# A change to a kernel

A Trainium2 kernel in Tile. Each change is traced through the code before it is run; then its result is given, and at the end why.

## The inputs

From the reference program:

~~~python
D_MODEL = 1024
BATCH = 1
SEQ = 4096
DEPTH = 1
HEAD_DIM = 64
MIX_WIDTH = D_MODEL
ATTN_WIDTH = MIX_WIDTH // 2
ATTN_Q_HEADS = ATTN_WIDTH // HEAD_DIM
ATTN_KV_HEADS = 2
KV_WIDTH = ATTN_KV_HEADS * HEAD_DIM
WINDOW = 128
ATTN_BLOCK = 128
RWKV_WIDTH = MIX_WIDTH // 4
RWKV_HEADS = RWKV_WIDTH // HEAD_DIM
DECAY_LORA = 64
ICLR_LORA = 64
RWKV_LN_EPS = 64e-5
GLA_VAL_WIDTH = MIX_WIDTH // 4
GLA_HEADS = 4
GLA_VAL_DIM = GLA_VAL_WIDTH // GLA_HEADS
GLA_KEY_WIDTH = GLA_VAL_WIDTH // 2
GLA_KEY_DIM = GLA_KEY_WIDTH // GLA_HEADS
GLA_GATE_LORA = 16
GLA_GATE_NORMALIZER = 16.0
GLA_CHUNK = 64
IN_SPLITS = (ATTN_WIDTH, KV_WIDTH, KV_WIDTH, ATTN_WIDTH,
             3 * RWKV_WIDTH, RWKV_WIDTH,
             GLA_KEY_WIDTH, GLA_KEY_WIDTH, GLA_VAL_WIDTH, GLA_VAL_WIDTH)
IN_WIDTH = 2 * ATTN_WIDTH + 2 * KV_WIDTH + 4 * RWKV_WIDTH + 2 * GLA_KEY_WIDTH + 2 * GLA_VAL_WIDTH
NORM_EPS = 1e-6
kernel_name = "hybrid_swa_rwkv7_gla_parallel_heads"
~~~

The reference program's inputs, by name, type and shape:

~~~text
x: float32 [1, 4096, 1024]
c: float32 [1, 1024]
ada_w: float32 [1, 1024, 3072]
ada_b: float32 [1, 3072]
norm_pre: float32 [1, 1024]
norm_post: float32 [1, 1024]
w_in: float32 [1, 1024, 3072]
w_out: float32 [1, 1024, 1024]
attn_sinks: float32 [1, 8]
rwkv_mu_rkv: float32 [1, 768]
rwkv_mu_w: float32 [1, 1024]
rwkv_mu_a: float32 [1, 1024]
rwkv_w0: float32 [1, 256]
rwkv_w1: float32 [1, 1024, 64]
rwkv_w2: float32 [1, 64, 256]
rwkv_a0: float32 [1, 256]
rwkv_a1: float32 [1, 1024, 64]
rwkv_a2: float32 [1, 64, 256]
rwkv_k_k: float32 [1, 256]
rwkv_k_a: float32 [1, 256]
rwkv_r_k: float32 [1, 4, 64]
rwkv_ln_w: float32 [1, 256]
rwkv_ln_b: float32 [1, 256]
gla_gk1: float32 [1, 1024, 16]
gla_gk2: float32 [1, 16, 128]
gla_gk_b: float32 [1, 128]
gla_norm_w: float32 [1, 64]
~~~

## The kernel

This version passes the check below. Parts that the changes do not touch are left out, as marked.

~~~python
import itertools
import math
from contextlib import ExitStack
import numpy as np
import concourse.bass as bass
import concourse.tile as tile
from concourse import mybir
from concourse._compat import with_exitstack
F16 = mybir.dt.float16
F32 = mybir.dt.float32
BF16 = mybir.dt.bfloat16
I32 = mybir.dt.int32
AF = mybir.ActivationFunctionType
ALU = mybir.AluOpType
AX = mybir.AxisListType
PSUM = bass.MemoryType.PSUM
DRAM = bass.MemoryType.DRAM
P = 128
D = 1024
T = 4096
NT = 256
NS = T // NT
KD = D // P
HD = 64
EM05 = math.exp(-0.5)
LN2 = math.log(2.0)
GATE_LIMIT = 30.0
HOP, VL, AL, PL = 0.4, 0.2, 0.2, 0.06
EXP_TABLE, LN_TABLE = 1, 2
LIFT = {}
LAG = {"l": 150}
URGENT = 150
TILING_WAIT = 0.6
LANES = ((0.06, 1.04e-3, VL), (0.02, 1.0e-3, AL), (0.1, 2.3e-3, 0.0), (0.0, 1e-3 / 2.4, PL), (0.05, 0.0, 2.0))
SIZE = {F16: 2, BF16: 2, F32: 4, I32: 4}
ENGINES = ("PE", "DVE", "Activation", "Pool", "SP")
HOP_FROM = {"PE": 0.037, "DVE": 0.034, "Activation": 0.034, "Pool": 0.06, "SP": 0.6}
HOP_INTO = {"PE": 0.02, "Pool": 0.04, "SP": 0.03}
class Pool:
    def __init__(self, pool, bufs, held):
        self.pool, self.bufs, self.held = pool, bufs, held
    def tile(self, shape, dt, bufs=None, **kw):
        t = self.pool.tile(shape, dt, **kw) if bufs is None else self.pool.tile(shape, dt, bufs=bufs, **kw)
        self.held[t.tensor.name] = self.bufs if bufs is None else bufs
        return t
class Step:
    __slots__ = ("ins", "eng", "occ", "lat", "table", "array", "bytes", "half", "rank", "needs", "turn", "start", "end", "then", "joint")
class Order:
    def __init__(self, tc):
        self.tc, self.held, self.masks, self.lag, self.urgent, self.joint = tc, {}, {}, 0, 0, 0
        self.behind = None
        self.steps = []
        self.wrote, self.read, self.users, self.slots, self.known = {}, {}, {}, {}, set()
    def pool(self, pool, bufs=1):
        return Pool(pool, bufs, self.held)
# ... lines 56 to 75 left out
    def note(self, eng, name, outs, ins, func, r):
        st = Step()
        st.ins, st.eng, st.table, st.array, st.bytes, st.then = r.ins, str(eng.engine).split(".")[-1], None, None, 0, []
        st.joint = self.joint
        st.half, st.rank = None, len(self.steps) + self.lag
# ... lines 81 to 97 left out
        elif e == "SP":
            st.bytes = math.prod(ins[0].shape) * SIZE[ins[0].dtype]
            kb = st.bytes / 1024
            st.occ = 0.47
            st.lat = next((t for k, t in ((8, 1.9), (32, 2.0), (128, 2.3), (256, 2.6), (512, 3.5)) if kb <= k), 4.8)
        elif e == "Activation":
            st.occ = (0.05 if on_psum else 0.093) + 0.093 * (len(ins) - 1) + 0.832e-3 * n
# ... lines 105 to 134 left out
        k, st.needs, st.turn = len(self.steps), {}, []
# ... lines 136 to 138 left out
        tiles = {a.tensor.name: a.tensor for a in [*outs, *ins]}
        if e == "SP" and self.behind is not None:
            st.turn.append(self.behind)
        def need(j, data=False):
            st.needs[j] = st.needs.get(j, False) or data
        for t, tensor in tiles.items():
# ... lines 145 to 159 left out
        def meet(a, b):
            return a[1] < b[2] and b[1] < a[2] and (a[3] is None or a[3] & b[3])
        def covered(a, b):
            return b[1] <= a[1] and a[2] <= b[2] and (a[3] is None or not a[3] & ~b[3])
        for a in in_r:
            for w, j in self.wrote.get(a[0], ()):
                if meet(a, w):
                    need(j, True)
        for a in out_r:
            if a[3] is not None:
                for old in (self.wrote, self.read):
                    for w, j in old.get(a[0], ()):
                        if meet(a, w):
                            need(j)
                    old[a[0]] = [(w, j) for w, j in old.get(a[0], ()) if not covered(w, a)]
            self.wrote.setdefault(a[0], []).append((a, k))
        for a in in_r:
# ... lines 177 to 181 left out
    def forget(self):
        self.steps = []
        for table in (self.wrote, self.read, self.users):
            table.clear()
    def pin(self):
# ... lines 187 to 189 left out
        for k, st in enumerate(steps):
# ... lines 191 to 196 left out
        for k, st in enumerate(steps):
# ... lines 198 to 201 left out
        for k, st in enumerate(steps):
            if head[k] == k and not left[k]:
                ready[st.eng][k] = 0.0
        free = dict.fromkeys(ENGINES, 0.0)
        cells, mode, table, pipe, half = [0.0] * 16, None, None, 0.0, {}
        last, count = {}, 0
        while count < len(steps):
# ... lines 209 to 218 left out
            for k in bursts.get(k, [k]):
# ... lines 220 to 229 left out
                else:
                    if st.half is not None:
                        was, half[e] = half.get(e, st.half), st.half
                        if was[0] != st.half[0] or None not in (was[1], st.half[1]) and was[1] != st.half[1]:
                            t = max(t, free[e] + 0.115)
                    if st.table is not None and st.table != table:
                        t, table = max(t, free[e] + 1.28), st.table
                    free[e], st.end = t + st.occ, t + st.lat
                    if st.bytes:
                        pipe = max(pipe, t + 1.7) + st.bytes / 310e3
                        st.end = max(st.end, pipe)
                st.start = t
                if e in last:
                    self.tc.add_manual_dep(
                        st.ins, last[e], mybir.DependencyInfo(mybir.DependencyClass.NoSync, mybir.DependencyReason.DATA))
                last[e], count = st.ins.name, count + 1
                for q in st.then:
# ... lines 247 to 249 left out
                    if k in to.needs and e != to.eng:
                        at = max(at, st.end + HOP_FROM[e] + HOP_INTO.get(to.eng, 0.0))
                    elif k in to.needs and (e == "SP" or e != "PE" and to.needs[k]):
                        at = max(at, st.end + (0.05 if e == "SP" else 0.03))
# ... lines 254 to 257 left out
class Model:
    def __init__(self, tc):
        self.tc, self.lift, self.stage, self.order = tc, 0, None, Order(tc)
        self.wrote, self.read, self.banks = {}, {}, {}
        self.now = self.pipe = 0.0
        self.shared = True
        self.gate, self.at = None, 0
    def time(self, ap):
        return self.wrote.get(ap.tensor.name, (0.0, None))[0] + HOP
    def bank(self, tag):
        return max(self.read.get(self.banks.get(tag, [""])[0], {}).values(), default=0.0) + HOP
    def take(self, tag, bufs, name):
        held = self.banks.setdefault(tag, [])
        if len(held) == bufs:
            self.read[name] = dict(self.read.get(held.pop(0), {}))
        held.append(name)
class Lane:
    def __init__(self, model, eng, fixed, rate, late, serial=False):
        self.model, self.eng, self.fixed, self.rate, self.late, self.clock, self.table = model, eng, fixed, rate, late, 0.0, 0
        self.serial, self.busy = serial, []
    def __getattr__(self, name):
        f = getattr(self.eng, name)
        def call(*args, **kw):
# ... lines 281 to 283 left out
            self.model.tc.cur_priority += lift
            aps = [a for a in (*args, *kw.values()) if isinstance(a, bass.AP)]
            outs = [aps[0].tensor.name] + ([kw["accum_out"].tensor.name] if kw.get("accum_out") is not None else [])
            accum = kw.get("accum_out")
            self.model.order.behind = self.model.gate if self.model.stage in ("c", "g") else None
            self.model.order.lag = LAG.get(self.model.stage, 0) - self.model.order.urgent
            self.model.order.note(self.eng, name, aps[:1] + ([] if accum is None else [accum]),
                                  [a for a in aps[1:] if a is not accum], next((a for a in args if isinstance(a, AF)), None), r)
            m, t = self.model, self.clock if self.serial else self.model.now
            for o in [a.tensor.name for a in aps[1:]] + outs:
                w, by = m.wrote.get(o, (0.0, self))
                t = t if by is self else max(t, w + HOP)
            for o in outs:
                t = max([t] + [v + HOP for by, v in m.read.get(o, {}).items() if by is not self])
            n = max(math.prod(a.shape[1:]) for a in aps[:2]) if name != "matmul" else math.prod(aps[0].shape[1:])
            if name in ("matmul", "transpose") and self.rate < 0.5e-3:
                n = math.prod(aps[0].shape[1:]) * (4 if aps[1].dtype == F32 else 1) * (1 if aps[0].shape[0] > 64 else 0.55)
            load = 0.0
            if name == "activation" and aps is not None:
                func = [a for a in args if isinstance(a, AF)][0]
                table = LN_TABLE if func == AF.Ln else EXP_TABLE if func in (AF.Exp, AF.Tanh) else self.table
# ... lines 305 to 325 left out
            for o in outs:
                m.wrote[o] = (end, self)
            for a in aps[1:]:
                m.read.setdefault(a.tensor.name, {})[self] = end
            return r
        return call
VC = {}
# ... lines 333 to 337 left out
NVC = _o
@with_exitstack
def hybrid_kernel(ctx, tc, x, xc, rows, ada1, adaw, w1, wl, w2, wo, cst, abias, out):
    nc = tc.nc
    model = Model(tc)
    V = Lane(model, nc.vector, *LANES[0])
    S = Lane(model, nc.scalar, *LANES[1])
    G = Lane(model, nc.gpsimd, *LANES[2])
    PE = Lane(model, nc.tensor, *LANES[3], serial=True)
    SP = Lane(model, nc.sync, *LANES[4])
    def pool_of(at, name, bufs=1, **kw):
        return model.order.pool(at.enter_context(tc.tile_pool(name=name, bufs=bufs, **kw)), bufs)
    cp = pool_of(ctx, "const", 1)
    dp = pool_of(ctx, "dram", 1, space=DRAM)
    st = pool_of(ctx, "small", 3)
    first = cp.tile([P, 2 * P + NVC], F32, name="first")
    SP.dma_start(first, cst[:, 0 : 2 * P + NVC])
    ident, ones, vt = first[:, 0:P], first[:, P : 2 * P], first[:, 2 * P :]
    def vcol(name, j=None):
        a, b = VC[name]
        return vt[:, a:b] if j is None else vt[:, a + j : a + j + 1]
    expo = cp.tile([P, 8], F32, name="expo")
    V.memset(expo, -0.5)
    def rsqrt(y, v, n):
        G.tensor_tensor(y, v, expo[:, :n], op=ALU.pow)
    def pow2(sc, inv, ss):
        e = st.tile([P, 1], I32, tag="p2e", name="p2e")
        V.tensor_single_scalar(e, ss.bitcast(I32), 23, op=ALU.logical_shift_right)
        V.tensor_single_scalar(e, e, 1, op=ALU.add)
        V.tensor_single_scalar(e, e, 1, op=ALU.logical_shift_right)
        e2 = st.tile([P, 1], I32, tag="p2f", name="p2f")
        V.tensor_scalar(e2, e, -1, 204, op0=ALU.mult, op1=ALU.add)
        V.tensor_single_scalar(sc.bitcast(I32), e2, 23, op=ALU.logical_shift_left)
        V.tensor_single_scalar(e, e, 50, op=ALU.add)
        V.tensor_single_scalar(inv.bitcast(I32), e, 23, op=ALU.logical_shift_left)
    hscr = dp.tile([NS, P, 2 * KD * NT], F16, name="hscr")
    gscr = dp.tile([1, D], F32, name="gscr")
    wscr = dp.tile([7, P, 2, KD * 256], F16, name="wscr")
    woscr = dp.tile([7, P, KD // 2, 4, 2, P], F16, name="woscr")
    mscr = dp.tile([NS, P, 4 * NT], F32, name="mscr")
    vscr = dp.tile([NS, NT, P], F32, name="vscr")
    gs = cp.tile([P, KD], F32, name="gs")
    sh = cp.tile([P, KD], F32, name="sh")
    hscale = cp.tile([P, 1], F32, name="hscale")
    hinv = cp.tile([P, 1], F32, name="hinv")
    scol = cp.tile([P, KD], F32, name="scol")
    def load_w(hi, lo, inv, s32, src=None, gen=None, sp=None):
# ... lines 385 to 388 left out
        ss = st.tile([P, 1], F32, tag="wss", name="wss")
        S.activation(hi, s32, AF.Square, accum_out=ss)
        sp = mt("wssp") if sp is None else sp
        PE.matmul(sp[:, 0:1], ones, ss, start=True, stop=True)
        tot = st.tile([P, 1], F32, tag="wtot", name="wtot")
        V.tensor_copy(tot, sp[:, 0:1])
        sc = st.tile([P, 1], F32, tag="wsc", name="wsc")
        pow2(sc, inv, tot)
        S.activation(hi, s32, AF.Identity, scale=sc)
        V.scalar_tensor_tensor(lo, s32, sc, hi, op0=ALU.mult, op1=ALU.subtract)
    ps = pool_of(ctx, "ps", 1, space=PSUM)
    def pst(tag, name, bufs=1):
        bufs = 2 if tag == "pj" else bufs
        t = ps.tile([P, 512], F32, tag=tag, name=name, bufs=bufs)
        model.take(tag, bufs, t.tensor.name)
        return t
    def pjt(name):
        return pst("pj", name, 2)
    def mt(name):
        return pst("m", name)
    def mq(name):
        return pst("mq", name)
    wa = pool_of(ctx, "wa", 1)
    sp_ = pool_of(ctx, "shared", 1)
    def t_hT(name="hT"):
        return sp_.tile([P, 2, KD, NT], F16, tag="hT", name=name, bufs=2)
    def t_x(name="xt"):
        return sp_.tile([P, 2, D], F32, tag="xt", name=name, bufs=1)
    def t_A(shape, name, dt=F32):
        return sp_.tile(shape, dt, tag="AT", name=name, bufs=2)
    def wslot(name):
        return wa.tile([P, KD, 256], F16, tag="w", name=name, bufs=10)
    def run(steps):
        for _ in steps:
            pass
    def proj(po, W, c0, cw, hT):
        whi, wlo = W[0], W[1]
        n = 0
        for k in range(KD):
            for a, b in ((whi, 0), (whi, 1), (wlo, 0)):
                PE.matmul(po, a[:, k, c0 : c0 + cw], hT[:, b, k, :], start=(n == 0), stop=(n == 3 * KD - 1))
                n += 1
            yield
    def proj_tok(po, W, c0, cw, hT, t0):
        whi, wlo = W[0], W[1]
        n = 0
        for k in range(KD):
            for a, b in ((whi, 0), (wlo, 0), (whi, 1)):
                PE.matmul(po, hT[:, b, k, t0 : t0 + P], a[:, k, c0 : c0 + cw], start=(n == 0), stop=(n == 3 * KD - 1))
                n += 1
            yield
    E = [dict() for _ in range(NS)]
    burst = itertools.count(1)
    def joint(on=True):
        model.order.joint = next(burst) if on else 0
    live = []
    done = set()
    def streams(*lst):
        for rank, name, gen, i in lst:
            live.append([rank, i if i is not None else 0, name, gen(i), (), 0.0, ()])
    def emit():
        while live:
            live.sort(key=lambda s: s[:2])
            best = None
            for s in live:
                if any(k[1] >= 0 and k not in done for k in s[4]):
                    continue
                t = max([s[5]] + [model.bank(b) for b in s[6]])
                if best is None or t < when:
                    best, when = s, t
                if t <= PE.clock:
                    break
            assert best is not None, [(s[2], s[1], s[4]) for s in live]
            PE.clock = max(PE.clock, when)
            model.now = PE.clock
            model.lift, model.stage, model.at = LIFT.get(best[2], 0), best[2], best[1]
            need = next(best[3], done)
            if need is done:
                done.add((best[2], best[1]))
                live.remove(best)
                continue
            need = () if need is None else need if isinstance(need, list) else [need]
            best[4] = [k for k in need if isinstance(k, tuple)]
            best[5] = max([PE.clock if not need else 0.0] + [model.time(t) for t in need if isinstance(t, bass.AP)])
            best[6] = [k for k in need if isinstance(k, str)]
    def w1src(n):
        return w1[:, n * 2048 : min((n + 1) * 2048, w1.shape[1])].rearrange("p (k c) -> p k c", k=KD)
    th = st.tile([P, KD], F32, tag="cth", name="cth")
# ... lines 477 to 479 left out
    def gla_values(hT, W, vg, a, pv):
        if W["gv"][0].shape[-1] == 272:
            yield from proj_tok(pv[:, :272], W["gv"], 0, 272, hT, a * P)
        else:
            yield from proj_tok(pv[:, :256], W["gv"], 0, 256, hT, a * P)
            yield from proj_tok(pv[:, 256:272], W["gk1"], 0, 16, hT, a * P)
        S.activation(vg[:, a, 0:256], pv[:, :256], AF.Identity, scale=W["gv"][2])
        S.activation(vg[:, a, 256:272], pv[:, 256:272], AF.Identity, scale=W["gk1"][2])
# ... lines 488 to 502 left out
    def gla_norm(osb, osq):
        S.activation(osq, osb, AF.Square)
        og = st.tile([P, 8], F32, tag="og", name="og")
        V.tensor_reduce(og, osq.rearrange("p a (h n) -> p (a h) n", n=HD), axis=AX.X, op=ALU.add)
        V.tensor_scalar(og, og, 1.0 / HD, 1e-5, op0=ALU.mult, op1=ALU.add)
        orr = st.tile([P, 8], F32, tag="orr", name="orr")
        rsqrt(orr, og, 8)
        o3 = osb.rearrange("p a (h n) -> p (a h) n", n=HD)
        V.tensor_tensor(o3, o3, orr.rearrange("p (g o) -> p g o", o=1).to_broadcast([P, 8, HD]), op=ALU.mult)
    def gla_mix(osb, dst, ot):
        for a in range(2):
            for b in range(2):
                PE.transpose(ot[:, b * NT + a * P : b * NT + (a + 1) * P], osb[:, a, b * P : (b + 1) * P], ident)
        S.activation(dst.rearrange("p b n -> p (b n)"), ot, AF.Identity, scale=vcol("gnw"))
    w_inv = [cp.tile([P, 1], F32, name=f"winv{n}") for n in range(8)]
    wo_ss = cp.tile([P, 2 * KD], F32, name="wo_ss")
    wo_sc = cp.tile([P, 1], F32, name="wo_sc")
    g_h = [cp.tile([P, 1], F32, name=f"gh{n}") for n in range(4)]
    lsc = cp.tile([P, 8], F32, name="lsc")
    fneg = cp.tile([P, 8], F32, name="fneg")
    fiv = cp.tile([P, 8], F32, name="fiv")
    k_sc = cp.tile([P, 2], F32, name="k_sc")
    kq_s = cp.tile([P, 1], F32, name="kq_s")
    kept = cp.tile([P, 392], F32, name="kept")
    bdm, gk2s, sinks = kept[:, 0:256], kept[0:17, 256:384], kept[:, 384:392]
    with ExitStack() as p1:
# ... lines 529 to 534 left out
        class pp:
            @staticmethod
            def tile(shape, dt, name):
                return wk1["early" if name in soon else "lasts" if name in late else "middle"].tile(shape, dt, name=name)
        def wt(shape, name, bufs=1, dt=F32, tag=None):
            tag = tag or name
            return wk1[tag].tile(shape, dt, tag=tag, name=name, bufs=bufs)
        def b2(shape, name, dt=F32):
            return wt(shape, name, 3, dt, "b2")
        def b1(shape, name, dt=F32):
            return wt(shape, name, 3, dt, "b1")
        def cs2(shape, name, dt=F32):
            return wt(shape, name, 2, dt, "c2")
        def cs1(shape, name, dt=F32):
            return wt(shape, name, 4, dt, "c1")
        def cs3(shape, name, dt=F32):
            return wt(shape, name, 2, dt, "c3")
        RING = ("RA", "UV", "KB", "RA", "AT", "AT", "AT", "AT")
        stc = itertools.count()
        atq = []
        def half_tile(tag=None):
            tag = tag or RING[next(stc) % len(RING)]
            if tag == "AT":
                if not atq:
                    t = t_A([P, 2, 1024], "stg")
                    atq.extend(t[:, a, :] for a in range(2))
                t = atq.pop(0)
            else:
                t = wt([P, 1024], "stg" + tag, 2 if tag in ("RA", "UV") else 1, tag=tag)
            return t
        tables = pp.tile([P, 771], F32, name="tables")
        masks = pp.tile([P, 3 * P + 32], F32, name="masks")
        w2s, a2s, w0s = tables[0:HD, 0:256], tables[:, 0:256], tables[0:HD, 256:512]
        CT, CTG = tables[:, 512:642], tables[:, 642:771]
        rmask, gmask, tdelta, tmask = [masks[:, n * P : min((n + 1) * P, 3 * P + 32)] for n in range(4)]
        def load_constants():
            at = 2 * P + NVC
            for t in (tables, masks, kept):
                SP.dma_start(t, cst[:, at : at + t.shape[-1]])
                at += t.shape[-1]
        def load_tokens(i, a):
            xh = wt([P, D], "xh", 1)
            SP.dma_start(xh, x[i * NT + a * P : i * NT + (a + 1) * P, :])
            E[i]["xh"] = xh
        def load_channels(i):
            xt = E[i]["xt"] = t_x().rearrange("p a d -> p (a d)").rearrange("p (k t) -> p k t", k=KD)
            SP.dma_start(xt, xc[i])
        scolb = pp.tile([P, KD, 32], F32, name="scolb")
        V.tensor_copy(scolb, scol.rearrange("p (k o) -> p k o", o=1).to_broadcast([P, KD, 32]))
        Wt = {}
        gvh = wk1["gvh"].tile([P, KD, 272], F16, name="gvh")
        gvl = wk1["gvl"].tile([P, KD, 272], F16, name="gvl")
        for name in ("gv", "gk1", "L", "k", "r", "v", "gqk"):
            inv = cp.tile([P, 1], F32, name="iv" + name)
            Wt[name] = (gvh, gvl, inv) if name in ("gv", "gk1") else (wslot(name + "h"), wslot(name + "l"), inv)
        def w_pieces(n):
            r = []
            for h in range(2):
                t = half_tile()
                SP.dma_start(t, w1[:, n * 2048 + h * 1024 : n * 2048 + (h + 1) * 1024])
                r.append((slice(4 * h, 4 * h + 4), t.rearrange("p (k c) -> p k c", k=4)))
            return r
        def split_w(name, pieces, cols=slice(0, 256), plain=False):
            hi, lo, inv = Wt[name][0][:, :, cols], Wt[name][1][:, :, cols], Wt[name][2]
            ss = st.tile([P, 2], F32, tag="wss2", name="wss2")
# ... lines 600 to 606 left out
            tot = st.tile([P, 1], F32, tag="wtot", name="wtot")
            V.tensor_reduce(tot, sp[:, 0:m], axis=AX.X, op=ALU.add)
            sc = st.tile([P, 1], F32, tag="wsc", name="wsc")
# ... lines 610 to 614 left out
        def finish_w(name):
            inv = Wt[name][2]
            V.tensor_scalar(inv, inv, hinv, None, op0=ALU.mult)
            if name in "rkv":
                n = "rkv".index(name)
                js = slice(2 * n, 2 * n + 2)
                V.tensor_scalar(mu_s[:, js], vcol("mu")[:, js], inv, None, op0=ALU.mult)
                V.tensor_scalar(mu_c[:, js], mu_c[:, js], inv, None, op0=ALU.mult)
            elif name == "gqk":
                V.tensor_single_scalar(gq_s, inv, 32.0 ** -0.5, op=ALU.mult)
            done.add(("W" + name, 0))
        gq_s = cp.tile([P, 1], F32, name="gq_s")
        mu_s = pp.tile([P, 6], F32, name="mu_s")
        mu_c = pp.tile([P, 6], F32, name="mu_c")
# ... lines 629 to 636 left out
        def early():
            yield from split_w("gv", gvp)
            yield from split_w("gk1", [(slice(0, KD), gks)], slice(256, 272))
            L32 = [(slice(4 * h, 4 * h + 4), half_tile(("BK", "UV")[h]).rearrange("p (k c) -> p k c", k=4)) for h in range(2)]
            for ks, t in L32:
                for k in range(4):
                    V.tensor_scalar(t[:, k, 128:192], wlt[:, ks.start + k, 0:64], vcol("muw", ks.start + k), None, op0=ALU.mult)
                    V.tensor_scalar(t[:, k, 192:256], wlt[:, ks.start + k, 64:128], vcol("mua", ks.start + k), None, op0=ALU.mult)
                V.tensor_sub(t[:, :, 0:128], wlt[:, ks, :], t[:, :, 128:256])
                yield
            yield from split_w("L", L32)
        adp = pst("at", "adp")
        for n in range(2 * KD):
            k, half = n // 2, n % 2
            aw = wa.tile([P, 1024], F32, tag="w", name="aw", bufs=10) if n < KD else half_tile()
# ... lines 652 to 662 left out
        def columns(j):
            return adt[:, :, j : j + 2, 0].rearrange("p c j -> p j c")
# ... lines 665 to 667 left out
        hs = st.tile([P, 4], F32, tag="hs", name="hs")
        junk8 = st.tile([P, KD], F32, tag="junk8", name="junk8")
# ... lines 670 to 682 left out
        def stage_l(_):
            for name, p in late:
                yield from split_w(name, p)
                finish_w(name)
        lnb8 = pp.tile([P, 1], F32, name="lnb8")
        V.memset(lnb8, 8.0 * LN2)
        a0h = pp.tile([P, 2], F32, name="a0h")
        V.tensor_single_scalar(a0h, vcol("a0"), 0.5, op=ALU.mult)
        kkh = pp.tile([P, 2], F32, name="kkh")
        V.tensor_single_scalar(kkh, vcol("kk"), 0.5, op=ALU.mult)
        kah = pp.tile([P, 2], F32, name="kah")
        V.tensor_single_scalar(kah, vcol("ka"), 0.5, op=ALU.mult)
        kam = pp.tile([P, 2], F32, name="kam")
        V.tensor_scalar(kam, vcol("ka"), -0.5, 1.0, op0=ALU.mult, op1=ALU.add)
        lnx = pp.tile([P, 4], F32, name="lnx")
# ... lines 698 to 701 left out
        Sst = [pp.tile([P, 2, HD], F32, name=f"Sst{j}") for j in range(2)]
        Gst = [pp.tile([P, 256], F32, name=f"Gst{j}") for j in range(2)]
        Gpk = [pp.tile([P, HD], F32, name=f"Gpk{j}") for j in range(2)]
# ... lines 705 to 707 left out
        uw = pp.tile([HD, NT], F32, name="uw")
        w0p = [pp.tile([HD, 256], BF16, name=f"w0p{j}") for j in range(2)]
        one16 = pp.tile([HD, HD], BF16, name="one16")
# ... lines 711 to 717 left out
        tfs = [pp.tile([P, 8, HD], F32, name=f"tf{j}") for j in range(2)]
        for j in range(2):
            G.memset(tfs[j], 0.0)
        td = pp.tile([P, 8, 32], F32, name="td")
        G.memset(td, 0.0)
        gmax = cp.tile([P, 1], F32, name="gmax")
        G.memset(gmax, 0.0)
        def piece(src, at):
            s32 = wt([P, 512], "cs", 2)
            SP.dma_start(s32, src[:, at : at + 512])
            return s32
        def split_tile():
            return wt([P, 4, 2, P], "ch", 2, F16)
        def square(s32, to, cols=None):
            z = split_tile().rearrange("p c h n -> p (c h n)")
            if cols is None:
                S.activation(z[:, 0:512], s32, AF.Square, accum_out=to)
            else:
                S.activation(z[:, 0 : 2 * cols].rearrange("p (a n) -> p a n", a=2),
                             s32.rearrange("p (a n) -> p a n", a=2)[:, :, 0:cols], AF.Square, accum_out=to)
        def total(ss, sc, inv):
            sst = st.tile([P, 1], F32, tag="wss", name="wss")
            V.tensor_reduce(sst, ss, axis=AX.X, op=ALU.add)
            yield [sst, "mq"]
            sp = mq("wssp")
            PE.matmul(sp[:, 0:1], ones, sst, start=True, stop=True)
            tot = st.tile([P, 1], F32, tag="wtot", name="wtot")
            V.tensor_copy(tot, sp[:, 0:1])
            pow2(sc, inv, tot)
        def wo_squares(h):
            for j in range(8 * h, 8 * h + 8):
                s32 = piece(wo, j * 512)
                yield [s32]
                square(s32, wo_ss[:, j : j + 1])
            if h:
                yield from total(wo_ss, wo_sc, w_inv[7])
# ... lines 754 to 761 left out
            def parts(t, p, m):
                t = t.rearrange("p h n -> p (h n)") if m == 2 else t
                t = t.rearrange("p (c n) -> p c n", n=P)
                z = split_tile()[:, 0 : 2 * m]
                S.activation(z[:, :, 0, :], t, AF.Identity, scale=wo_sc)
                V.scalar_tensor_tensor(z[:, :, 1, :], t, wo_sc, z[:, :, 0, :], op0=ALU.mult, op1=ALU.subtract)
                for n in range(m):
                    to = woscr[p + n, :, k, 2 * c : 2 * c + 2]
                    SP.dma_start(to.rearrange("p c h n -> p c (h n)"), z[:, 2 * n : 2 * n + 2].rearrange("p c h n -> p c (h n)"))
# ... lines 771 to 780 left out
        def stage_c(i):
            yield [("c", i - 1), ("vg", i)]
            for n in ((0,), (1, 2), (3,), (4, 5), (6,))[i] if i < 5 else ():
                inv = w_inv[n]
                ss = st.tile([P, 2, 4], F32, tag="wss8", name="wss8")
# ... lines 786 to 793 left out
                sc = st.tile([P, 1], F32, tag="wsc", name="wsc")
# ... lines 795 to 820 left out
        def stage_g(_):
            for g in range(2):
# ... lines 823 to 835 left out
                yield [acc, "m"]
                gp2 = mt("gp2")
                PE.matmul(gp2, ones, acc.rearrange("p n c -> p (n c)"), start=True, stop=True)
                gr = acc.rearrange("p n c -> p (n c)")
                V.tensor_copy(gr[0:1, :], gp2[0:1, :])
                SP.dma_start(gscr[:, g * 512 : (g + 1) * 512], gr[0:1, :])
        def stage_a(i):
            yield [("a", i - 1), ("p", i - 2)]
            e = E[i]
            ssx = st.tile([P, 2], F32, tag="ssx", name="ssx")
# ... lines 846 to 850 left out
            if i:
                load_channels(i)
            xt = e["xt"]
            yield [ssx]
            msx = st.tile([P, 2], F32, tag="msx", name="msx")
            V.tensor_scalar(msx, ssx, 1.0 / D, 1e-6, op0=ALU.mult, op1=ALU.add)
            rsx = st.tile([P, 2], F32, tag="rsx", name="rsx")
            rsqrt(rsx, msx, 2)
            yield [rsx, xt, "tr"]
            rb = pst("tr", "rb")[:, :NT]
            for a in range(2):
                PE.transpose(rb[:, a * P : (a + 1) * P], rsx[:, a : a + 1].to_broadcast([P, P]), ident)
            hT = t_hT()
            e["hT"] = hT
            for h in range(2):
                ks = slice(4 * h, 4 * h + 4)
                V.tensor_tensor(xt[:, ks], xt[:, ks], rb.rearrange("p (o t) -> p o t", o=1).to_broadcast([P, 4, NT]), op=ALU.mult)
            for kp in range(KD // 2):
                ks = slice(2 * kp, 2 * kp + 2)
                for k in (2 * kp, 2 * kp + 1):
                    S.activation(xt[:, k], xt[:, k], AF.Identity, scale=gs[:, k : k + 1], bias=sh[:, k : k + 1])
                S.activation(hT[:, 0, ks], xt[:, ks], AF.Identity)
                V.tensor_sub(hT[:, 1, ks], xt[:, ks], hT[:, 0, ks])
                yield [xt]
            SP.dma_start(hscr[i], hT.rearrange("p a k t -> p (a k t)"))
        def stage_p(i):
# ... lines 877 to 882 left out
            for a in range(2):
                yield ["pj"]
                yield from gla_values(hT, Wt, vg, a, pjt("pv"))
            done.add(("vg", i))
            yield [("WL", 0), Wt["L"][1], "pj"]
            lp = pjt("lp")
            for b in (1, 0):
# ... lines 890 to 904 left out
            for n, nm in ((1, "k"), (0, "r"), (2, "v")):
                zb[n] = wt([P, 2, NT + 1], f"zb{n}", 1)
                yield [("W" + nm, 0), Wt[nm][1], "pj"]
                zz = pjt("zz")
                for b in range(2):
# ... lines 910 to 925 left out
                yield
            yield [("Wgqk", 0), Wt["gqk"][1], "pj"]
            gqk = pjt("gqk")
            for b in range(2):
# ... lines 930 to 938 left out
        def stage_d(i):
# ... lines 940 to 944 left out
            gl = wt([P, NT], "gl", 1)
            yield from gla_gate(vg, b1([17, NT], "zlT"), b1([P, NT], "ga"), gl, mt)
            yield [gl, "m"]
            cgp = mt("cgp")
            for a in range(2):
                PE.matmul(cgp[:, a * 129 : (a + 1) * 129], gl[:, a * P : (a + 1) * P], CTG, start=True, stop=True)
            egp = wt([P, 2, 129], "egp", 2)
            egm = wt([P, 2, 129], "egm", 2)
# ... lines 953 to 956 left out
            gm2 = st.tile([P, 2], F32, tag="gm2", name="gm2")
# ... lines 958 to 961 left out
            S.activation(egp, cgc, AF.Exp)
            S.activation(egm, cgc, AF.Exp, scale=-1.0)
            yield [("x1", i)]
            x1 = e["x1"]
            yield [x1]
            S.activation(uw, x1[0:64, :], AF.Tanh)
            yield [uw, ("z", i - 1), "m", "tr"]
            wps, aps = mt("wps"), pst("tr", "aps")
            joint()
            for n in range(2):
                cols = slice(n * NT, n * NT + NT)
                for h, hs in enumerate(half):
                    PE.matmul(aps[hs, cols], a2s[64:128, n * P + 64 * h : n * P + 64 * h + 64], x1[64:128, :], start=True, stop=True)
                    PE.matmul(wps[hs, cols], one16, w0p[1], start=True, stop=False)
                    PE.matmul(wps[hs, cols], uw[:, n * P + 64 * h : n * P + 64 * h + 64], w2s, start=False, stop=True)
            joint(False)
            gw = wt([P, 2, NT], "gw")
            S.activation(gw, wps.rearrange("p (a n) -> p a n", a=2), AF.Tanh, scale=0.5)
            V.tensor_scalar(gw, gw, 1.0, -0.5 * EM05, op0=ALU.add, op1=ALU.mult)
            ta = wt([P, 2, NT], "ta")
            e["ta"] = ta
            for b in range(2):
                S.activation(ta[:, b, :], aps[:, b * NT : (b + 1) * NT], AF.Tanh, scale=0.5, bias=a0h[:, b : b + 1])
            yield [gw, "m", "tr"]
            ep = wt([P, 2, 4, 65], "ep", 1)
            em = wt([P, 2, 4, 65], "em", 1)
            e["ep"], e["em"] = ep, em
            cw = [pst(tag, "cw")[:, 0:260] for tag in ("m", "tr")]
            joint()
            for b in range(2):
                for a in range(2):
                    for h, hs in enumerate(half):
                        for c, cs in enumerate(half):
                            PE.matmul(cw[c][hs, (2 * b + a) * 65 : (2 * b + a + 1) * 65],
                                      gw[cs, a, b * P + 64 * h : b * P + 64 * h + 64], CT[cs, 65 * c : 65 * c + 65],
                                      start=True, stop=True)
            joint(False)
            for c in range(2):
                for t, sg in ((ep, 1.0), (em, -1.0)):
                    S.activation(t.rearrange("p b (a c) n -> p c (b a) n", c=2)[:, c], cw[c].rearrange("p (g n) -> p g n", g=4),
                                 AF.Exp, scale=sg)
            yield [("q2", i - 2)]
# ... lines 1004 to 1009 left out
        def head_sums(sq, name):
            half = (slice(0, 64), slice(64, 128))
            sums = [pst(tag, name)[:, 0:NT] for tag in ("mq", "at")]
            joint()
            for b in range(2):
                for h in range(2):
                    rows = half[h ^ b]
                    PE.matmul(sums[b][half[h]], ones[rows, 0:HD], sq[rows, b, :], start=True, stop=True)
            joint(False)
            return sums
        def stage_qa(i):
# ... lines 1021 to 1044 left out
            KB = wt([P, 2, 4, 2, HD], "KB", 1)
            RA = wt([P, 2, 4, 2, HD], "RA", 2)
            e["KB"], e["RA"] = KB, RA
            def ch(t):
                return t.rearrange("p b (c n) -> p (b c) n", n=HD)
# ... lines 1050 to 1067 left out
            AT = t_A([P, 2, 4, 2, P], "AT")
# ... lines 1069 to 1086 left out
            adr = e["adr"] = dp.tile([2, 4, 8, 16, 16], F32, name="adr", tag="adr", bufs=2)
# ... lines 1088 to 1093 left out
        def stage_qb(i):
            yield [("qa", i), ("qb", i - 1)]
            adr, AT = E[i]["adr"], E[i]["AT"]
            AS = wt([P, 16, 16], "AS", 1)
# ... lines 1098 to 1100 left out
            TT = cs3([P, 8, 16], "TT")
# ... lines 1102 to 1110 left out
            tdr = dp.tile([2, 4, 8, 16, 16], F32, name="tdr", tag="tdr", bufs=2)
# ... lines 1112 to 1130 left out
            def fl(t):
                return t.rearrange("p g t -> p (g t)")
# ... lines 1133 to 1240 left out
        def stage_v(i):
# ... lines 1242 to 1251 left out
            UV = wt([P, 2, 4, 2, HD], "UV", 2)
# ... lines 1253 to 1265 left out
        def stage_k(i):
            yield [("q2", i - 1), ("z", i)]
            e = E[i]
            KB = e["KB"]
            BK = e["BK"] = wt([P, 2, 4, 2, HD], "BK", 1)
# ... lines 1271 to 1279 left out
        def stage_q2(i):
# ... lines 1281 to 1284 left out
            ysb = wt([P, 8, HD], "ysb", 1)
            yp = pst("y", "yp").rearrange("p (c b n) -> p c b n", c=4, b=2)
            half = (slice(0, 64), slice(64, 128))
            heads = [(b, hb) for b in range(2) for hb in range(2)]
            for c in range(4):
# ... lines 1290 to 1292 left out
                if c == 0 and i > 0:
                    V.tensor_tensor(Sc, Sc, em0.to_broadcast([P, 2, HD]), op=ALU.mult)
                    yield [Sc, "sq"]
                rp = pst("sq", "rp")[:, 0:P].rearrange("p (b n) -> p b n", b=2)
                for b, hb in heads:
                    PE.matmul(rp[half[1 - hb], b, :], AT[half[hb], hb, c, b, 0:64], UV[half[hb], hb, c, b, :],
                              start=(b == 0), stop=False)
                for b, hb in heads:
                    PE.matmul(rp[half[1 - hb], b, :], RA[half[hb], b, c, 0, :], Sc[half[hb], b, :], start=False, stop=(b == 1))
                    PE.matmul(yp[half[hb], c, b, :], RA[half[hb], b, c, 1, :], Sc[half[hb], b, :],
                              start=(c == 0 and b == 0), stop=False)
                rs = wt([P, 2, HD], "rs", 2)
                V.tensor_copy(rs, rp)
                yield [rs, "sq"]
                up = pst("sq", "up")[:, 0:P].rearrange("p (b n) -> p b n", b=2)
                for b, hb in heads:
                    PE.matmul(up[half[1 - hb], b, :], tf[half[1 - hb], 2 * c + b, :], rs[half[1 - hb], b, :],
# ... lines 1310 to 1313 left out
                BK = e["BK"]
                sp_ = pst("sq", "sp")[:, 0:P].rearrange("p (b n) -> p b n", b=2)
                for b, hb in heads:
                    PE.matmul(sp_[half[hb], b, :], BK[:, hb, c, b, :], UV[:, hb, c, b, :], start=(b == 0), stop=(b == 1))
# ... lines 1318 to 1320 left out
                for b, hb in heads:
                    PE.matmul(yp[half[hb], c, b, :], AT[:, hb, c, b, 64:128], UV[:, hb, c, b, :], start=False,
                              stop=(c == 3 and b == 1))
                yield [Sn, "sq"]
            S.copy(ysb, yp.rearrange("p c b n -> p (c b) n"))
            bst = st.tile([P, 8, 6], F32, tag="bst", name="bst")
            mv = st.tile([P, 8, 2], F32, tag="mv", name="mv")
# ... lines 1328 to 1330 left out
            ve = st.tile([P, 8], F32, tag="ve", name="ve")
            V.tensor_single_scalar(ve, mv[:, :, 1], 64e-5, op=ALU.add)
            yr = st.tile([P, 8], F32, tag="yr", name="yr")
# ... lines 1334 to 1349 left out
        for i in range(NS):
            streams((0, "q2", stage_q2, i), (1, "k", stage_k, i), (2, "qc", stage_qc, i), (3, "qb", stage_qb, i),
                    (4, "qa", stage_qa, i), (5, "v", stage_v, i), (6, "r", stage_r, i), (7, "w", stage_d, i),
                    (8, "a", stage_a, i), (9, "c", stage_c, i), (10, "p", stage_p, i))
        emit()
        model.order.pin()
    def pool2(name):
        return pool_of(ctx, name, 1, reuse_waits="tile")
    pools = {n: pool2("work2" + n) for n in (
        "q", "kT", "vt", "w5", "w6", "ab", "v4", "pr", "mxa", "ag", "mtp", "mxb", "sm1", "o1", "o6", "o4", "o5", "ov")}
    def wt(shape, name, bufs=1, dt=F32):
        return pools[name].tile(shape, dt, tag=name, name=name, bufs=bufs)
    def t_k():
        return wt([P, 2, 2, NT + P], "kT", 2, F16), wt([P, 2, P], "vt", 1), [wt([P, 4, P], "v4", 5) for _ in range(2)]
    ab = pools["ab"].tile([P, 8, 256], BF16, name="ab")
    Wq = []
    def load_2(n, h, l):
        SP.dma_start(h.rearrange("p k c -> p (k c)"), wscr[n, :, 0])
        SP.dma_start(l.rearrange("p k c -> p (k c)"), wscr[n, :, 1])
        return h, l, w_inv[n]
    def stage_w(_):
# ... lines 1371 to 1373 left out
        for n in order:
            slot = wslot if n < 5 else lambda name: pools[f"w{name[1]}"].tile([P, KD, 256], F16, name=name)
# ... lines 1376 to 1384 left out
    def stage_v(_):
        nc.scalar.dma_start(gn, gscr[0:1, :].to_broadcast([P, D]))
        for a in range(2):
            SP.dma_start(xo, rows[1 + a : 2 + a, :].to_broadcast([P, D]))
            yield [xo]
            V.tensor_tensor(gn, gn, xo, op=(ALU.add, ALU.mult)[a])
    F = [dict() for _ in range(NS)]
    fi = cp.tile([1, 1], I32, name="fi")
    def flag_tile():
        fp = mt("fp")
        PE.transpose(fp[:1, :P], gmax, ident)
        fl = st.tile([1, 2], F32, tag="fl", name="fl")
        V.tensor_reduce(fl[:, 0:1], fp[:1, :P], axis=AX.X, op=ALU.max)
        V.tensor_single_scalar(fl[:, 1:2], fl[:, 0:1], GATE_LIMIT, op=ALU.is_le)
        V.tensor_copy(fi, fl[:, 1:2])
    def load_h(i):
        if i < NS and "hT" not in F[i]:
            F[i]["hT"] = t_hT()
            SP.dma_start(F[i]["hT"].rearrange("p a k t -> p (a k t)"), hscr[i])
    def qkv(i):
# ... lines 1405 to 1416 left out
        done.add(("qkv", i))
    def heads_of(hT, q, kT, vt_, pj, pv):
        lohi = (slice(0, 64), slice(64, 128))
        yield ["pj"]
        kp = pj("kp")
        yield from proj(kp[:, :NT], Wq[2], 0, P, hT)
        model.order.urgent = URGENT
        for kv in range(2):
            sl = lohi[kv]
            for o in lohi:
                S.activation(kT[o, kv, 0, P:], kp[sl, :NT], AF.Identity, scale=kq_s[sl])
            for o in lohi:
                V.scalar_tensor_tensor(kT[o, kv, 1, P:], kp[sl, :NT], kq_s[sl], kT[sl, kv, 0, P:],
# ... lines 1430 to 1450 left out
    def spread_values(vt_, v4, i):
        SP.dma_start(vscr[i].rearrange("(a p) c -> p a c", p=P), vt_)
        for a in range(2):
            for g in range(4):
                SP.dma_start(v4[a][32 * g : 32 * g + 32], vscr[i, a * P : (a + 1) * P].rearrange("(s k) c -> k s c", k=32))
    def gates(i):
        yield [("og", i - 2)]
        f = F[i]
        f["ag"] = ag = t_A([P, 8, NT], "ag") if i == 0 else pools["ag"].tile([P, 8, NT], F32, name="ag2") if i == 1 else F[i - 2]["ag"]
        yield from gates_of(f["hT"], ag, pjt)
        done.add(("gates", i))
    def gates_of(hT, ag, pj):
        for n in range(4):
            yield ["pj"]
            gp_ = pj("gp")
            for b in range(2):
                yield from proj(gp_[:, b * NT : (b + 1) * NT], Wq[3 + n], b * P, P, hT)
            av = ag[:, 2 * n : 2 * n + 2, :].rearrange("p b n -> p (b n)")
            model.order.urgent = URGENT
            S.activation(av, gp_, AF.Tanh, scale=g_h[n])
            V.scalar_tensor_tensor(av, av, 1.0, gp_, op0=ALU.add, op1=ALU.mult)
            model.order.urgent = 0
    def stage_s(i):
        yield [("qkv", i), ("s", i - 1), ("o", i - 2)]
        f = F[i]
        q, kT, v4 = f["q"], f["kT"], f["v"]
        sct, ovt = (("at", "tr"), ("at", "tr", "m", "mq")) if i < 1 else (("at", "sq"), ("tr", "m", "y", "mq"))
        yield [q, kT, *sct]
        vblk = [F[i - 1]["v"][1] if i > 0 else None, *v4]
        mx = f["mx"] = wt([P, 4, NT], "mxa", 2)
        for a in range(2):
            yield from attend(q, kT, vblk, mx, a, i == 0 and a == 0, sct=sct, ovt=ovt)
    def attend(q, kT, vblk, mx, a, first, before=None, sct=("at", "sq"), ovt=("tr", "m", "y", "mq")):
        k0 = P if first else 0
        pr = [wt([P, 4, 256], "pr", 3) for _ in range(2)]
        m = st.tile([P, 8], F32, tag="m", name="m")
# ... lines 1487 to 1502 left out
        nm = st.tile([P, 8], F32, tag="nm", name="nm")
        V.tensor_mul(nm, m, fneg)
        es = st.tile([P, 8], F32, tag="es", name="es")
        V.tensor_sub(es, sinks, m)
        V.tensor_mul(es, es, lsc)
        sm = st.tile([P, 8], F32, tag="sm", name="sm")
# ... lines 1509 to 1515 left out
        rd = st.tile([P, 8], F32, tag="rd", name="rd")
# ... lines 1517 to 1546 left out
    def block(i, n):
        f = F[i]
        t = blocks[len(split) % len(blocks)]
        split.append((i, n))
        f["blk"].append(t)
        S.activation(t[:, 0], f["src"][n], AF.Identity, scale=f["msc"])
        V.scalar_tensor_tensor(t[:, 1], f["src"][n], f["msc"], t[:, 0], op0=ALU.mult, op1=ALU.subtract)
    def mix_scale(mss):
        mp = mq("mp")
        PE.matmul(mp[:, 0:2], ones, mss, start=True, stop=True)
        mtot = st.tile([P, 1], F32, tag="mtot", name="mtot")
        V.tensor_reduce(mtot, mp[:, 0:2], axis=AX.X, op=ALU.add)
        msc = st.tile([P, 1], F32, tag="msc", name="msc")
        miv = st.tile([P, 1], F32, tag="miv", name="miv")
        pow2(msc, miv, mtot)
        oi = st.tile([P, 1], F32, tag="oi", name="oi")
        V.tensor_mul(oi, miv, w_inv[7])
        return msc, oi
    def stage_m(i):
# ... lines 1566 to 1571 left out
        def last(n):
            return [(f"o{n}", i - 1)] if i == NS - 1 else []
        mss = st.tile([P, 2], F32, tag="mss", name="mss")
# ... lines 1575 to 1606 left out
    def load_o(t, n):
        for h in range(2):
            SP.dma_start(t[:, 2 * h : 2 * h + 2], woscr[n, :, 2 * h : 2 * h + 2])
    PRODUCTS = ((0, False), (1, True), (6, True), (3, False), (4, True), (5, True), (2, False))
    def last_square(f, h, part, sums):
        z = f["end"][h]
        cols = slice(part * 512, part * 512 + 512)
        S.activation(f["junk"][:, 0:512], f["yl"][h][:, cols], AF.Square, scale=f["oi32"], accum_out=sums[:, part : part + 1])
        V.tensor_tensor(z[:, cols], f["yl"][h][:, cols], gn[:, cols], op=ALU.mult)
    def last_norm(f, h, sums, xt):
        v, y = [st.tile([P, 1], F32, tag=f"ln{n}", name=f"ln{n}") for n in range(2)]
# ... lines 1618 to 1628 left out
    def outp(i):
# ... lines 1630 to 1639 left out
        def product(po, n):
            yield [f["blk"][n]]
            A, (w, stays) = f["blk"][n], PRODUCTS[n]
            W = Wr[w] if stays else Wv
# ... lines 1644 to 1657 left out
        def full(n):
            yield ["pj"]
            po = pjt("op")
            yield from product(po, n)
            f["po"] = po
        def add(to, z):
            model.order.urgent = URGENT
            V.tensor_tensor(to, f["po"], z, op=ALU.add)
            model.order.urgent = 0
        (y11, y12), (y21, y22) = [[y[:, c1], y[:, c2]] for y in yv]
        end = i == NS - 1
        if end:
            f["yl"], (f["junk"], *f["end"]) = yv, [wt([P, 4, 256], "pr", 3).rearrange("p j n -> p (j n)") for _ in range(3)]
            oi32 = f["oi32"] = st.tile([P, 1], F32, tag="oi32", name="oi32")
            V.tensor_single_scalar(oi32, f["oi"], 1.0 / 32, op=ALU.mult)
            sums = [st.tile([P, 2], F32, tag="lsum", name="lsum") for _ in range(2)]
# ... lines 1674 to 1712 left out
    def norm(oi, yv, xt, junk, dst):
        sy = st.tile([P, 1], F32, tag="sy", name="sy")
        S.activation(junk, yv, AF.Square, scale=oi, accum_out=sy)
        V.tensor_scalar(sy, sy, 1.0 / D, 1e-6, op0=ALU.mult, op1=ALU.add)
        ry = st.tile([P, 1], F32, tag="ry", name="ry")
        rsqrt(ry, sy, 1)
        V.tensor_mul(ry, ry, oi)
        V.scalar_tensor_tensor(yv, yv, ry, gn, op0=ALU.mult, op1=ALU.mult)
        V.tensor_add(yv, yv, xt)
        SP.dma_start(dst, yv)
# ... lines 1723 to 1737 left out
    def stage_first(_):
        yield from qkv(0)
        yield from gates(0)
        yield from qkv(1)
# ... lines 1742 to 1748 left out
    for n, stays in PRODUCTS:
        if stays:
            Wr[n] = pools[f"o{n}"].tile([P, KD // 2, 4, 2, P], F16, name=f"o{n}")
    Wv = pools["ov"].tile([P, KD // 2, 4, 2, P], F16, name="ov")
# ... lines 1753 to 1758 left out
    mtp = pools["mtp"].tile([P, 4, 2, 4, P], F16, name="mtp")
# ... lines 1760 to 1772 left out
    vg = fxt[:, 0:546].rearrange("p (a n) -> p a n", a=2)
# ... lines 1774 to 1778 left out
    finv = st.tile([P, 1], F32, tag="finv", name="finv")
# ... lines 1780 to 1783 left out
    with tc.If(flag == 0):
# ... lines 1785 to 1826 left out
        with tc.For_i(0, NS, 1) as iv:
# ... lines 1828 to 1835 left out
            fss = st.tile([P, 2], F32, tag="mss", name="fss")
# ... lines 1837 to 1909 left out
    def blk(w):
        return w.reshape(KD, P, w.shape[1]).transpose(1, 0, 2).reshape(P, -1)
# ... lines 1912 to 1938 left out
def kernel(**inputs):
    import concourse.bacc as _bacc
    from concourse.bass_utils import run_bass_kernel_spmd as _run
    arrays = _layout(inputs)
    nc = _bacc.Bacc("TRN2", target_bir_lowering=False, num_devices=1, dynamic_dma_scratch_size=1024)
    args = [nc.dram_tensor(n, a.shape, mybir.dt.from_np(a.dtype), kind="ExternalInput").ap() for n, a in arrays.items()]
    args.append(nc.dram_tensor("out_0", (T, D), F32, kind="ExternalOutput").ap())
    with tile.TileContext(nc) as tc:
        hybrid_kernel(tc, *args)
    r = _run(nc, [arrays], core_ids=[0])
    return np.asarray(r.results[0]["out_0"]).reshape(1, T, D)
~~~

## The check

Each version is built for the chip and then run in the instruction-level simulator with its race detector on. The run must end, and the outputs must be finite and agree with the reference within bounds. A version can fail by a data race, a semaphore race, a deadlock, NaN or inf, wrong values, a read of memory that it has not written, or a refusal by the build. The simulator fills memory that was never written with NaN and refuses most reads of bytes that still belong to an earlier tile. Tile gives a tile its slot at its first write; tiles of one tag take their slots in the order in which the code first writes them, while other ready work may be reordered; a deadlock over slots is found when the kernel is built.

## Change 1, to the kernel above

~~~diff
--- before.py
+++ after.py
@@ -402,8 +402,11 @@
         t = ps.tile([P, 512], F32, tag=tag, name=name, bufs=bufs)
         model.take(tag, bufs, t.tensor.name)
         return t
+    ring = itertools.cycle(("pj", "pj", "tr"))
+    wide = [True]
     def pjt(name):
-        return pst("pj", name, 2)
+        tag = next(ring) if wide[0] else "pj"
+        return pst(tag, name, 2 if tag == "pj" else 1)
     def mt(name):
         return pst("m", name)
     def mq(name):
@@ -856,8 +859,8 @@
             V.tensor_scalar(msx, ssx, 1.0 / D, 1e-6, op0=ALU.mult, op1=ALU.add)
             rsx = st.tile([P, 2], F32, tag="rsx", name="rsx")
             rsqrt(rsx, msx, 2)
-            yield [rsx, xt, "tr"]
-            rb = pst("tr", "rb")[:, :NT]
+            yield [rsx, xt, "m"]
+            rb = pst("m", "rb")[:, :NT]
             for a in range(2):
                 PE.transpose(rb[:, a * P : (a + 1) * P], rsx[:, a : a + 1].to_broadcast([P, P]), ident)
             hT = t_hT()
@@ -965,8 +968,8 @@
             x1 = e["x1"]
             yield [x1]
             S.activation(uw, x1[0:64, :], AF.Tanh)
-            yield [uw, ("z", i - 1), "m", "tr"]
-            wps, aps = mt("wps"), pst("tr", "aps")
+            yield [uw, ("z", i - 1), "m", "y"]
+            wps, aps = mt("wps"), pst("y", "aps")
             joint()
             for n in range(2):
                 cols = slice(n * NT, n * NT + NT)
@@ -982,11 +985,11 @@
             e["ta"] = ta
             for b in range(2):
                 S.activation(ta[:, b, :], aps[:, b * NT : (b + 1) * NT], AF.Tanh, scale=0.5, bias=a0h[:, b : b + 1])
-            yield [gw, "m", "tr"]
+            yield [gw, "m", "y"]
             ep = wt([P, 2, 4, 65], "ep", 1)
             em = wt([P, 2, 4, 65], "em", 1)
             e["ep"], e["em"] = ep, em
-            cw = [pst(tag, "cw")[:, 0:260] for tag in ("m", "tr")]
+            cw = [pst(tag, "cw")[:, 0:260] for tag in ("m", "y")]
             joint()
             for b in range(2):
                 for a in range(2):
@@ -1353,6 +1356,7 @@
                     (8, "a", stage_a, i), (9, "c", stage_c, i), (10, "p", stage_p, i))
         emit()
         model.order.pin()
+        wide[0] = False
     def pool2(name):
         return pool_of(ctx, name, 1, reuse_waits="tile")
     pools = {n: pool2("work2" + n) for n in (
~~~

### Trace

1. Hunks in order.
 - `pjt`: tags now cycle `pj, pj, tr` while `wide[0]` is true. `tr` has 1 bank, `pj` has 2.
 - `stage_a`: `rb` moves from `tr` to `m`, and the yield hint follows.
 - `stage_d`: `aps` moves from `tr` to `y`, and the hint follows.
 - `stage_d`: the second half of `cw` moves from `tr` to `y`, and the hint follows.
 - After phase 1's `pin()`: `wide[0] = False`.

2. Bank count. Printed tags are pj×2, m, mq, tr, at, y, sq, which makes 8 tiles of `[P, 512]` F32, or 2 KiB per partition each. The Trainium skill's PSUM page gives 8 banks of 2 KiB. No tag is added, and `pst` passes bufs=2 only for `pj`. Space is unchanged.

3. Ring by hand. The printed phase 1 calls of `stage_p` are pv, pv, lp, zz, zz, zz, gqk, seven per trip if nothing unseen calls `pjt`. Trip 0 gives pj, pj, tr, pj, pj, tr, pj. Trip 1 starts at pj, tr, pj, pj, tr, pj, pj. By trip 15, 105 calls have gone by, and 105 mod 3 = 0, so it starts as trip 0 did. All results are `[P, 512]` in shape, and `pv` uses columns 0 to 271 at most. Each fits one bank.

4. Does a `tr` projection stay open across yields while another stream takes `tr`? `proj` and `proj_tok` yield after every k, so the tile is open for many emitter turns. The printed phase 1 users of `tr` were `rb`, `aps` and half of `cw`, and all three move away. Parts of other stages are left out, and no guess is made about them. On the printed lines `tr` belongs to `pjt` alone. The hint stays `"pj"`, which only supplies a time to `emit`; Tile still guards the slot.

5. `rb` in `m`. The lines `rb = pst("m", "rb")`, two transposes and two `V.tensor_tensor` reads run without a yield between them. The tile is therefore opened and last used in one uninterrupted stretch of code. Other printed `m` users (`wps`, `cgp`, `gp2`, half of `cw`) also have their printed writes and reads without a `yield` in between; the middle of some is omitted. `gla_gate(..., mt)` is hidden. The transpose is F32 into F32 PSUM, with the same operands as before. Nothing here fails on the printed text.

6. `aps` in `y`. The other `y` user in phase 1 is `yp = pst("y", "yp")` in `stage_q2`. Its life by the printed lines is:
 - created before `for c in range(4)`;
 - written at c=0 by `PE.matmul(yp[...], RA..., start=(c == 0 and b == 0), stop=False)`;
 - then `yield [rs, "sq"]`, more work, a write with `AT`, and `yield [Sn, "sq"]`;
 - this repeats for c=1, 2 and 3;
 - read only by `S.copy(ysb, ...)` after the loop.
 So `yp` is open across at least eight printed yields, two per chunk, plus a third in the chunk 0 branch for i>0. The bank has one slot.

7. Can `stage_d` run in one of those yields? The emitter picks any live stream whose keys are done and whose time is earliest. `stage_d(i)` at `aps` asks for `uw`, `("z", i - 1)`, `"m"` and `"y"`. No `q2` key appears there. The printed `yield [("q2", i - 2)]` comes only after `aps` and `cw`, so up to that point q2(i-2) may still be in progress. The line that marks `z` done is left out, as are the opening gates of `stage_d`.

8. Does the `"y"` hint keep `stage_d` out? `bank(tag)` returns the latest read of `banks[tag][0]`, that is of the newest holder with one slot. For an open `yp` no read has been noted yet, because matmuls into it are writes and only the final `S.copy` reads it. `take` copies the previous holder's reads into its name, so the hint gives the previous holder's last read plus HOP, an old time. It is only a time, never a key. An open `yp` therefore does not hold the hint back.

9. Take a middle trip, i=5, with q2(3) or q2(4) paused at `yield [rs, "sq"]` in chunk 1. `stage_d(5)` may be chosen while q2 waits for VectorE. It calls `pst("y", "aps")` and emits its matmuls. In code order the sequence on `y` is: yp chunk 0 writes, aps writes, aps reads, yp chunks 1 to 3, `S.copy`. Tile must give aps the slot only after yp's release, which depends on all accessors of yp, including `S.copy`.

10. Could reordering rescue this by placing the later yp matmuls ahead of aps? `pin` adds a NoSync dependency between consecutive steps on each engine: `self.tc.add_manual_dep(st.ins, last[e], ...)`. The PE order is thus fixed. The slot lines of `note` are left out, but a step is noted when emitted, and the yp matmuls of chunks 1 to 3 do not exist yet when aps is noted. An aps step that only needs the users known so far can be placed ahead of them. Then aps waits for yp's release, the release waits for `S.copy`, that waits for yp's chunk 3 matmul, and that matmul stands behind aps in the pinned PE order. The cycle is closed, and by the build's slot check it is found when the kernel is built.

11. `cw` on `y`: the same overlap. It follows `aps` after `yield [gw, "m", "y"]`, which again tests no q2 key, so a `yp` can also open between `aps` and `cw`. That gives a second chance for the cycle in every trip.

12. First and last trips. At i=0 there is no earlier q2, so `aps` and `cw` are clear. At i=15 q2(13) or q2(14) can be open. Between them some fourteen trips offer the overlap. Escape requires hidden gates, or an order of the emitter or of `pin`, that always make q2 finish first or start later.

13. Races and values. Tile orders accesses to one bank by tile, and `aps` and `cw` write full halves with `start=True` as before. If the slots resolve, the zero regions of aps (start=True, stop=True per product) see the same bank × quadrant pattern as on `tr`. No wrong value follows.

14. Phase 2: `wide[0] = False` comes after `emit()` and `pin()`, so `pjt` is back to `pj`. `sct` and `ovt` use `tr` and `y` after the phase 1 tiles have closed. No effect.

15. Weighing. The ring and `rb` hold on the printed lines. The one serious fault is the single `y` slot shared between a `yp` open across yields and `aps`/`cw`, which no printed key keeps apart. The forecast is a slot deadlock, found at build. The doubt lies in the hidden `z` line, the start of `stage_d` and the slot handling in `note`.

Verdict before the run: it deadlocks (chance of passing: 27 in 100).

### Result

The version deadlocked.

~~~text
DeadlockException: Deadlock detected!
Tile aps_2440 (needed by I-2441, InstMatmult from kernel.py::283) is waiting for a slot of tag 'y' of pool 'ps' (bufs=1); all of that tag's slots are held by yp_2198.
Tile cs_2618 (needed by I-2619, InstDMACopy from kernel.py::283) is waiting for a slot of tag 'cs' (without tag= or offset=, a tile's tag is its name) of pool 'work1cs' (bufs=2); all of that tag's slots are held by cs_2406, cs_2494.
Tile vg_3063 (needed by I-3064, InstMemset from kernel.py::283) is waiting for a slot of tag 'vg' (without tag= or offset=, a tile's tag is its name) of pool 'work1vg' (bufs=2); all of that tag's slots are held by vg_1205, vg_1970.
If the tiles on a line above must be live at the same time, raise bufs= for their tag or give some of them another tag.
  line 1950, in kernel: with tile.TileContext(nc) as tc:
~~~

## Trying a fix

Step 10 found it: `aps_2440` is refused the one slot of tag `y`, held by `yp_2198`. Step 11's `cw` shares the slip. The `cs` and `vg` lines likely follow. Both need a second bank whose holders close before yielding; printed `sq` tiles in `stage_q2` appear to do so.

~~~diff
--- before.py
+++ after.py
@@ -969,6 +969,6 @@
             yield [x1]
             S.activation(uw, x1[0:64, :], AF.Tanh)
-            yield [uw, ("z", i - 1), "m", "y"]
-            wps, aps = mt("wps"), pst("y", "aps")
+            yield [uw, ("z", i - 1), "m", "sq"]
+            wps, aps = mt("wps"), pst("sq", "aps")
             joint()
             for n in range(2):
@@ -986,9 +986,9 @@
             for b in range(2):
                 S.activation(ta[:, b, :], aps[:, b * NT : (b + 1) * NT], AF.Tanh, scale=0.5, bias=a0h[:, b : b + 1])
-            yield [gw, "m", "y"]
+            yield [gw, "m", "sq"]
             ep = wt([P, 2, 4, 65], "ep", 1)
             em = wt([P, 2, 4, 65], "em", 1)
             e["ep"], e["em"] = ep, em
-            cw = [pst(tag, "cw")[:, 0:260] for tag in ("m", "y")]
+            cw = [pst(tag, "cw")[:, 0:260] for tag in ("m", "sq")]
             joint()
             for b in range(2):
~~~

`aps` and `cw` no longer touch the bank of an open `yp`. Each is written and read without a yield between, and `rp` likewise closes before its yield, so `sq` should turn over in code order. The bank count stays eight. The main risks are the unprinted reads of `up` and `sp_`, and an unprinted holder of `sq`, or of `tr` against the wider ring, that stays open across a yield. A pass is likelier than not. Chance of passing: 77 in 100.

The patched version passed the check.

The run confirms that `aps` and `cw` on `sq` build and pass; it was not on a chip. It cures the fault and keeps the `pjt` ring, `rb` on `m` and `tr` free of `stage_d`. It gives up overlap of these tiles with `rp`, `up` and `sp_` on one slot. The reads of `up` and `sp_` are left out, so that they close before a yield was a guess. Neither move was tested alone.

## Why change 1 failed

A slot is released only after every accessor of its tile; that is how Tile works. The slot count and the pinned engine order stand in the code. A string in a yield list is a time, not a key, so where the pinned engine order puts another stream's tile of the same tag in between, a tile that stays open across yields needs a spare slot for that stream, or a real key against it. Before the change none was needed here: the printed phase 1 holders of `tr` were opened and last used without a yield.

On a chip. The build stops while the instructions are being ordered, so no program exists and nothing reaches a chip.

The trace in hindsight. Steps 6 to 10 decided it, and the cause is the real one. False: step 9's "yp chunk 0 writes, aps writes, aps reads, yp chunks 1 to 3", and step 10's "the yp matmuls of chunks 1 to 3 do not exist yet". With q2 paused at `yield [rs, "sq"]` in chunk 1, that chunk's RA matmuls into `yp` are already emitted; its AT matmuls and chunks 2 and 3 remain. The cycle stands. Step 6's third yield, in the chunk 0 branch, comes before yp's first printed write, so yp does not hold the slot there; the eight others stand. Step 7's "whose time is earliest" is false where several streams are ready: `emit` stops at the first one in rank order with `t <= PE.clock`. `q2` has rank 0, so `stage_d` gets its turn while q2 is live only where q2 waits for a key or its time is later than `PE.clock`, as in step 9. Step 11's "in every trip" is false for trip 0, as step 12 says. Step 10 rested on left-out slot lines of `note`, step 7 on the hidden `z` line. The result settles that no hidden gate kept q2 and `stage_d` apart. Step 11's second place, `cw` on `y`, was not reached by the message; the patched version moves it to `sq` together with `aps`, so no run shows whether it would have failed alone.

To carry over. When a tile moves to another tag, check whether other streams can hold all of that tag's slots across yields. If they can, check whether a real key, not only a time hint, keeps them apart under a pinned engine order.
